# A change to a kernel

A Trainium2 kernel in raw Bass. Each change is traced through the code before it is run; then its result is given, and at the end why.

## The inputs

From the reference program:

~~~python
D_MODEL = 1024
BATCH = 1
SEQ = 512
DEPTH = 2
HEAD_DIM = 64
N_GROUP_HEADS = 4
GROUP_WIDTH = N_GROUP_HEADS * HEAD_DIM
MIX_WIDTH = 4 * GROUP_WIDTH
MLA_Q_RANK = 256
MLA_KV_RANK = 128
MLA_NOPE = 64
MLA_ROPE = 32
MLA_V = 64
SWA_KV_HEADS = 2
SWA_WINDOW = 128
IDX_HEADS = 8
IDX_DIM = 32
DSA_TOPK = 256
FOX_HEADS = 4
D_FF = 4 * D_MODEL
ROPE_THETA = 10000.0
Q_BLOCK = 128
EPS = 1e-6
IN_SPLITS = (
    MLA_Q_RANK, MLA_KV_RANK, MLA_ROPE,
    GROUP_WIDTH, SWA_KV_HEADS * HEAD_DIM, SWA_KV_HEADS * HEAD_DIM,
    GROUP_WIDTH, GROUP_WIDTH, GROUP_WIDTH, IDX_HEADS * IDX_DIM, IDX_DIM, IDX_HEADS,
    GROUP_WIDTH, GROUP_WIDTH, GROUP_WIDTH, FOX_HEADS,
)
IN_WIDTH = sum(IN_SPLITS)
DEPTH_2 = 1
HEADS_PER_GROUP = 8
ATTN_GROUPS = ((128, 1), (512, 4), (2048, 16))
N_GROUPS = len(ATTN_GROUPS)
N_ATTN_HEADS = N_GROUPS * HEADS_PER_GROUP
ATTN_WIDTH = HEADS_PER_GROUP * HEAD_DIM
QKV_WIDTH = N_GROUPS * 3 * ATTN_WIDTH
BLOCK = 128
POOL_WINDOWS = (2, 4, 8, 16)
def setup_inputs(seed=0):
    out = dict(first_inputs(seed))
    for name, value in second_inputs(seed + 1).items():
        if name != "x":
            out[name + "_2"] = value
    return out
def setup_inputs(seed=0):
    import zlib
    import numpy as np
    out = dict(_drawn_inputs(seed))
    spreads = {}
    factors = {'mla_q_norm': 8.0,
     'mla_kv_norm': 6.039,
     'swa_sinks': 8.0,
     'fox_b_f': 2.867,
     'norm_g_2': 3.683,
     'b_ada_2': 8.0,
     'pool_scale_2': 3.308}
    for name, (base, spread) in spreads.items():
        noise = np.random.default_rng([zlib.crc32(name.encode()), seed]).standard_normal(out[name].shape)
        drawn = base * np.exp(spread * noise) if base else spread * noise
        out[name] = __import__('jax').numpy.asarray(drawn.astype(out[name].dtype))
    for name, factor in factors.items():
        out[name] = (out[name] * factor).astype(out[name].dtype)
    return out
~~~

## The kernel

This version passes the check below. Parts that the changes do not touch are left out, as marked.

~~~python
from contextlib import ExitStack
import math
import numpy as np
import concourse.bass as bass
from concourse import mybir
F32 = mybir.dt.float32
F32R = mybir.dt.float32r
BF16 = mybir.dt.bfloat16
ALU = mybir.AluOpType
ACT = mybir.ActivationFunctionType
AX = mybir.AxisListType
P = 128
D_MODEL = 1024
SEQ = 512
DEPTH = 2
TT = SEQ // P
KT = D_MODEL // P
D_FF = 4 * D_MODEL
EPS = 1e-6
TOP_K = 128
HEADS = 4
HD = 64
MLA_ROPE = 32
MLA_QK = 96
ROUNDS = TOP_K // 8
FOX_K = HD + 2
NEG = -1e30
# ... lines 28 to 38 left out
HALF_K = KT // 2
RAW_SLOTS = 4
SPLIT_SLOTS = 2
# ... lines 42 to 45 left out
FFN_JOB = OUT_JOB + 2
FFN_GROUPS = 4
# ... lines 48 to 64 left out
    at, pt = qk_units(0), {}
# ... lines 66 to 79 left out
SM_EXP = 0
LAYER_SM = SM_EXP + 2 * TT
# ... lines 82 to 85 left out
    half = dim // 2
# ... lines 87 to 93 left out
    before = np.where(j > i, 0.0, NEG)
# ... lines 95 to 99 left out
B2_H = 8
B2_HEADS = B2_H * len(B2_WINDOW)
STRIDE = 4
NUM_BUCKETS = 32
SKEW = 3 * P
# ... lines 105 to 109 left out
COL_Z = 3 * 3 * D_ATTN
COL_U = COL_Z + D_ATTN
# ... lines 112 to 128 stand in the diff
assert TOTAL_PIECES % RAW_SLOTS == 0
def unit2(job):
    return UNIT0 + TT * job + TT * max(0, job - BRANCH if job < OUT2 else 2)
def piece2(job):
    return PIECE0 + 2 * job
# ... lines 134 to 136 left out
    return [(g, m, 2 * a, 2, 2 if m else 1) for m in range(TT) for a in range(2)]
# ... lines 138 to 145 stand in the diff
    hot = np.zeros((NUM_BUCKETS + 1, 3, SKEW), np.float32)
    for g, (win, dil) in enumerate(B2_WINDOW):
        step = dil if g < 2 else STRIDE
# ... lines 149 to 168 left out
FIRST_GROUP_PIECE = 2 * FFN_JOB
# ... lines 170 to 176 left out
UNITS_CREDIT, PAIR_CREDIT, IDX_CREDIT = TT, 2, 4
class Steps:
    def __init__(self, eng, sem):
        self.eng, self.sem, self.n = eng, sem, 0
    def done(self, ins):
        self.n += 1
        ins.then_inc(self.sem, 1)
        self.eng.wait_ge(self.sem, self.n)
# ... lines 185 to 187 left out
class Room:
    def __init__(self, nc, at):
        self.nc, self.at = nc, at
    def place(self, name, shape, dt=F32):
        t = self.nc.alloc_sbuf_tensor_at(name, shape, dt, offset=self.at)
        self.at += -(-(2 if dt == BF16 else 4) * math.prod(shape[1:]) // 32) * 32
        return t
def build(nc, A, out):
    ctx = ExitStack()
    with ctx:
        def sem(name):
            return ctx.enter_context(nc.semaphore(name))
        c_rope64 = nc.inline_tensor(rope_tables(HD), "rope64_table")
        c_rope32 = nc.inline_tensor(rope_tables(MLA_ROPE), "rope32_table")
        c_mask = nc.inline_tensor(mask_tables(), "mask_table")
# ... lines 203 to 208 stand in the diff
        raw = base.place("raw", [P, RAW_SLOTS, HALF_K, 512])
        w_hi = base.place("w_hi", [P, SPLIT_SLOTS, HALF_K, 512], F32R)
        w_lo = base.place("w_lo", [P, SPLIT_SLOTS, HALF_K, 512], F32R)
        masks = base.place("masks", [P, 5 * P])
        window, causal, upto = masks[:, 0:2 * P], masks[:, P:2 * P], masks[:, 2 * P:3 * P]
        ones, ident = masks[:, 3 * P:4 * P], masks[:, 4 * P:5 * P]
# ... lines 215 to 219 left out
        sumsq, var, std = (base.place(n, [P, TT]) for n in ("sumsq", "var", "std"))
        rstd, newton, inv_square = (base.place(n, [P, TT]) for n in ("rstd", "newton", "inv_square"))
# ... lines 222 to 227 stand in the diff
        hT_at = base.at
        room = Room(nc, hT_at)
        h_hi, h_lo = room.place("h_hi", [P, KT, SEQ], F32R), room.place("h_lo", [P, KT, SEQ], F32R)
        free_at = room.at
        room = Room(nc, hT_at)
# ... lines 233 to 236 left out
        room = Room(nc, free_at)
# ... lines 238 to 241 left out
        early = Room(nc, room.at)
        cqT, ckvT = early.place("cqT", [P, 2, SEQ]), early.place("ckvT", [P, SEQ])
        rows_v = room.place("rows_v", [P, TT, 512])
# ... lines 245 to 251 stand in the diff
        qiT, kiT = room.place("qiT", [P, 2, SEQ]), room.place("kiT", [P, SEQ])
# ... lines 253 to 260 left out
        room = Room(nc, xn_at)
# ... lines 262 to 280 stand in the diff
        sum_a, sum_b = room.place("sum_a", [P, TT, PACK]), room.place("sum_b", [P, TT, PACK])
        last_at = max(last_at, room.at)
        room = Room(nc, stage_at)
        at_hi, at_lo = room.place("at_hi", [P, 4, SEQ], F32R), room.place("at_lo", [P, 4, SEQ], F32R)
        pt_hi, pt_lo = room.place("pt_hi", [P, 4, SEQ], F32R), room.place("pt_lo", [P, 4, SEQ], F32R)
# ... lines 286 to 297 stand in the diff
        best, part_a, part_b = (room.place(n, [P, TT, B2_H]) for n in ("best", "part_a", "part_b"))
        G = ctx.enter_context(nc.psum_tensor("G", [P, 4, 512], F32))
        S = ctx.enter_context(nc.psum_tensor("S", [P, 4, 512], F32))
# ... lines 301 to 304 left out
        high_ready, low_ready = sem("high_ready"), sem("low_ready")
        pieces_asked = sem("pieces_asked")
        half_used = sem("half_used")
        bank_filled, bank_drained = sem("bank_filled"), sem("bank_drained")
        tr_filled, tr_drained = sem("tr_filled"), sem("tr_drained")
# ... lines 310 to 312 left out
        small_filled, small_drained = sem("small_filled"), sem("small_drained")
# ... lines 314 to 316 left out
        sumsq_ready, var_ready, std_ready, xn_ready, rstd_ready = (
            sem(n) for n in ("sumsq_ready", "var_ready", "std_ready", "xn_ready", "rstd_ready"))
# ... lines 319 to 321 left out
        mix_split = sem("mix_split")
        idx_rows_ready, gate_abs_ready, gate_exp_ready, log_f_ready = (
            sem(n) for n in ("idx_rows_ready", "gate_abs_ready", "gate_exp_ready", "log_f_ready"))
# ... lines 325 to 333 stand in the diff
        combine_max, combine_exp = sem("combine_max"), sem("combine_exp")
        pack_ready, pack_saved, pack_loaded = sem("pack_ready"), sem("pack_saved"), sem("pack_loaded")
        z_rows_ready, sigma_ready, pooled_ready = sem("z_rows_ready"), sem("sigma_ready"), sem("pooled_ready")
# ... lines 337 to 345 stand in the diff
                c0 = {Z_JOB: COL_Z, U_JOB: COL_U, ZP_JOB: COL_ZP, GATE_JOBS: COL_GA, GATE_JOBS + 1: COL_GA + 512,
                      GATE_JOBS + 2: COL_GP, GATE_JOBS + 3: COL_GP + 512}[job]
                w, k0 = A["w_in_2"], half * HALF_K
            elif job < OUT2:
                w, c0, k0 = A["w_pool_br_2"] if half else A["w_attn_br_2"], 512 * (job - BRANCH), 0
            else:
                w, c0, k0 = A["w_out_2"], 512 * (job - OUT2), half * HALF_K
            return w[0, k0 * P:(k0 + HALF_K) * P, c0:c0 + 512].rearrange("(k p) n -> p k n", p=P)
# ... lines 354 to 365 stand in the diff
                (gate_row[:], A["b_ada_2"][0:1, 2 * D_MODEL:3 * D_MODEL].broadcast_to([P, D_MODEL])),
                (pool_gain[:], column(A["pool_scale_2"][0, :])),
# ... lines 368 to 391 stand in the diff
                    sp.wait_ge(pack_saved, 16)
                    sp.dma_start(sum_b[:], merge_dram.rearrange("(t p) c -> p t c", p=P)).then_inc(pack_loaded, 16)
                if job == ZP_JOB:
                    sp.wait_ge(z_rows_ready, 1)
                    sp.dma_start(pool_w[:], A["pool_w_2"][0].rearrange("g c e -> c g e")).then_inc(pool_w_loaded, 16)
            for t in range(TT):
                sp.wait_ge(out_ready, t + 1)
                sp.dma_start(out[0, P * t:P * t + P, :], X[:, t, :]).then_inc(out_saved, 16)
            sp.wait_ge(out_saved, 16 * TT)
# ... lines 401 to 404 left out
        def second_scalar(act, split_high, square_sums, square_roots):
            def ahead(job, half):
                c = 2 * (job + 1) + half
                s = c % RAW_SLOTS
                act.wait_ge(raw_loaded[s], DEPTH * LAYER_LOADS[s] + 16 * (c // RAW_SLOTS + 1))
                if half:
                    act.wait_ge(bank_filled, unit2(job + 1))
                elif BRANCH <= job < OUT2:
                    act.wait_ge(bank_filled, unit2(job) + TT)
                else:
                    act.wait_ge(half_used, DEPTH * LAYER_JOBS + job + 1 - (2 if job >= OUT2 else 0))
                act.activation(w_hi[:, c % SPLIT_SLOTS], raw[:, c % RAW_SLOTS], ACT.Copy).then_inc(high_ready, 1)
            def columns_out(job, place, func=ACT.Copy, scale=1.0):
# ... lines 418 to 442 stand in the diff
                if k >= 2:
                    act.wait_ge(tr_drained, TR2_NORM + k - 1 + PAIR_CREDIT)
                act.activation(h_full[:, k % 2, :], S[:, k % 4, :], ACT.Identity, scale=mod[:, KT + k:KT + k + 1],
                               bias=mod[:, k:k + 1]).then_inc(full_ready, 1)
            for gn, g in enumerate(B2_GROUPS):
# ... lines 448 to 455 stand in the diff
                    it = item_base(g) + i
                    act.wait_ge(neg2_ready, it + 1)
                    for e in range(2):
                        part = own(g, by_tile(g, prob2[:, it % 2, e, :]), blocks)
# ... lines 460 to 489 left out
            for job in range(BRANCH, OUT2 + 1):
                ahead(job, 0)
# ... lines 492 to 506 stand in the diff
                dve.wait_ge(std_ready, root_no + 1)
# ... lines 508 to 540 stand in the diff
                dve.tensor_tensor(h_lo[:, k, :], h_full[:, k % 2, :], h_hi[:, k, :].bitcast(F32),
                                  ALU.subtract).then_inc(tr_drained, 1)
            def row_maxima(g, i):
                it = item_base(g) + i
                _, m, tile0, tiles, blocks = ITEMS2[g][i]
# ... lines 546 to 582 left out
            def combine(no, m_a, d_a, m_b, d_b, last):
# ... lines 584 to 602 left out
                for t in range(TT):
# ... lines 604 to 609 stand in the diff
# ... lines 610 to 686 left out
            for j in range(2):
                for t in range(TT):
# ... lines 689 to 691 left out
                    dve.tensor_tensor(tmp, G[:, t, :], gate_row[:, at], ALU.mult).then_inc(bank_drained, 1)
                    dve.wait_ge(bank_drained, unit2(OUT2 + j) + t + 1 + UNITS_CREDIT)
# ... lines 694 to 736 stand in the diff
                pe.wait_ge(score_drained, SC0 + it + 1)
                q = slice(m, None, STRIDE) if g else slice(P * m, P * m + P)
# ... lines 739 to 771 left out
            for gn, g in enumerate(B2_GROUPS):
                all_drained(QKV + 3 * gn)
# ... lines 774 to 782 stand in the diff
# ... lines 783 to 857 left out
        def _(sp):
            def cols(w, l, half, c0, c1, k0=0):
                rows = slice((k0 + half * HALF_K) * P, (k0 + (half + 1) * HALF_K) * P)
                return w[bass.ds(l, 1), rows, c0:c1].rearrange("l (k p) n -> p (l k) n", p=P)
            def slot_free(value):
                sp.wait_ge(low_ready, value)
                sp.sem_inc(pieces_asked, 1)
            for t in range(TT):
                sp.dma_start(X[:, t, :], A["x"][0, P * t:P * t + P, :]).then_inc(x_loaded, 16)
# ... lines 867 to 873 stand in the diff
# ... lines 874 to 884 left out
                    if c == 1:
                        sp.wait_ge(tr_drained, l * LAYER_TR + PAIR_CREDIT)
                        for dst, src in (
# ... lines 888 to 890 left out
                            (kv_gain[:], A["mla_kv_norm"][bass.ds(l, 1), :].rearrange("l (k p) -> p (l k)", p=P)),
                            (sinks[:], A["swa_sinks"][bass.ds(l, 1), :].broadcast_to([P, HEADS])),
# ... lines 893 to 904 stand in the diff
                        n0, kh = 512 * (job % 2), slice(half * HALF_K, (half + 1) * HALF_K)
# ... lines 906 to 908 left out
                        else:
# ... lines 910 to 915 stand in the diff
# ... lines 916 to 918 left out
            def split_low(number, c):
                pool.wait_ge(high_ready, number + 1)
                for k in range(0, HALF_K, 2):
                    part = slice(k, k + 2)
# ... lines 923 to 925 left out
            def scale_probs(i, done):
                pool.wait_ge(inv_ready, done + (i + 1))
# ... lines 928 to 934 stand in the diff
# ... lines 935 to 945 left out
        def _(act):
# ... lines 947 to 953 left out
            def square_sums(rows, tile_added=None):
                for t in range(TT):
                    if tile_added:
                        tile_added(t)
                    ins = act.activation(rows[:, t, :], X[:, t, :], ACT.Square, accum_out=sumsq[:, t:t + 1])
                ins.then_inc(sumsq_ready, 1)
            def square_roots(root_no):
                act.wait_ge(var_ready, root_no + 1)
                act.activation(std[:], var[:], ACT.Sqrt).then_inc(std_ready, 1)
            def high_T(gain, tr, first=0, end=KT):
                for k in range(first, end):
                    act.wait_ge(tr_filled, tr + (k + 1))
                    scale = 1.0 if gain is None else gain[:, k:k + 1]
                    act.activation(h_hi[:, k, :], S[:, k % 4, :], ACT.Copy, scale=scale).then_inc(hi_ready, 1)
            act.wait_ge(slots_cleared, 1)
            for c in range(2):
# ... lines 970 to 976 stand in the diff
                    c = 2 * (job + 1) + half
                    s = c % RAW_SLOTS
                    upto = loads_upto(c) if job + 1 < FFN_JOB else LOADS_TO_GROUPS[s] + 16
                    split_high(c, l * LAYER_LOADS[s] + upto, jobs + (job + 1))
# ... lines 981 to 1120 left out
        def _(dve):
# ... lines 1122 to 1139 left out
            def normal_rows(norm_no, root_no, rows):
                inverse_norms(norm_no, root_no)
                for t in range(TT):
                    ins = dve.tensor_scalar(rows[:, t, :], X[:, t, :], rstd[:, t:t + 1], None, ALU.mult)
                return ins
# ... lines 1145 to 1162 left out
            dve.wait_ge(x_loaded, 16 * TT)
# ... lines 1164 to 1170 stand in the diff
                    dve.wait_ge(bank_drained, unit + (TT * (job + 1) + UNITS_CREDIT))
                dve.wait_ge(params_loaded, l * 96 + 96)
# ... lines 1173 to 1178 stand in the diff
                dve.tensor_copy(k_idx4[:].rearrange("p t (c d) -> p t c d", c=4), key).then_inc(idx_rows_ready, 1)
# ... lines 1180 to 1304 left out
                for i in range(NI + 2):
# ... lines 1306 to 1318 left out
                    if i == ROUNDS:
                        mark(3)
                        dve.engine_nop().then_inc(heads_ready, 1)
                for k in range(KT):
# ... lines 1323 to 1330 stand in the diff
                        dve.scalar_tensor_tensor(dst, G[:, t, :], factor, dst, ALU.mult, ALU.add).then_inc(bank_drained, 1)
# ... lines 1332 to 1334 left out
                low_T(gain2, l * HI_PER_LAYER + 2 * KT, HALF_K, KT)
# ... lines 1336 to 1344 stand in the diff
                        step.done(dve.tensor_tensor(square[:], relu[:, n % 2, :], relu[:, n % 2, :], ALU.mult))
                        step.done(dve.tensor_copy(u_hi[:, n, :], square[:]))
                        dve.tensor_tensor(u_lo[:, n, :], square[:], u_hi[:, n, :].bitcast(F32),
                                          ALU.subtract).then_inc(hidden_split, 1)
# ... lines 1349 to 1356 stand in the diff
            def three(dst, a_hi, a_lo, b_hi, b_lo, first, last):
                pe.matmul(dst, a_hi, b_hi, start=first, stop=False)
                pe.matmul(dst, a_hi, b_lo, start=False, stop=False)
                return pe.matmul(dst, a_lo, b_hi, start=False, stop=last)
            def product(unit, number, operands, n=512, inputs_ready=None, between=None):
                for half in range(2):
                    if inputs_ready:
                        inputs_ready(half)
                    pe.wait_ge(low_ready, number + (half + 1 + RAW_SLOTS))
                    for t in range(TT):
                        if half == 0:
                            pe.wait_ge(bank_drained, unit + (t + 1))
                        for kk in range(HALF_K):
                            ins = three(G[:, t, 0:n], *operands(t, half * HALF_K + kk, half, kk),
                                        half == 0 and kk == 0, half == 1 and kk == HALF_K - 1)
                        if half:
                            ins.then_inc(bank_filled, 1)
                    if half == 0:
                        ins.then_inc(half_used, 1)
                        if between:
                            between()
# ... lines 1378 to 1380 left out
            def in_columns(hi, lo):
                return lambda t, k, s, kk: (w_hi[:, s, kk, P * t:P * t + P], w_lo[:, s, kk, P * t:P * t + P],
                                            hi[:, k, :], lo[:, k, :])
            def turn_unit(tr, bank, parts):
                pe.wait_ge(tr_drained, tr + 1)
                turn(bank, parts)
# ... lines 1387 to 1393 left out
            def turn_rows(tr, rows_of, first=0, end=KT):
                for k in range(first, end):
                    pe.wait_ge(tr_drained, tr + (max(k - 3, 0) + PAIR_CREDIT))
# ... lines 1397 to 1403 stand in the diff
                    n = PROJ_N[job]
                    product(unit + TT * job, number + 2 * job, in_rows(h_hi, h_lo, n), n, inputs_ready)
                pe.wait_ge(bank_drained, unit + (UNITS_CREDIT + 1 - TT))
                turn_rows(tr + TR_NORM1, x_columns, 0, HALF_K)
# ... lines 1408 to 1413 stand in the diff
                    turn_unit(tr + (TR_IDX + n), S[:, 2 + (TR_IDX + n) % 2, :],
# ... lines 1415 to 1562 left out
    arrays, ins, outs = {}, {}, []
# ... lines 1564 to 1566 left out
        ins[name] = nc.dram_tensor(f"in_{name}_dram", a.shape, _mybir.dt.from_np(a.dtype), kind="ExternalInput").ap()
# ... lines 1568 to 1574 left out
~~~

## The check

Each version is built for the chip and then run in the instruction-level simulator with its race detector on. The run must end, and the outputs must be finite and agree with the reference within bounds. A version can fail by a data race, a semaphore race, a deadlock, NaN or inf, wrong values, a read of memory that it has not written, or a refusal by the build. The simulator fills memory that was never written with NaN and refuses most reads of bytes that still belong to an earlier tile.

## Change 1, to the kernel above

~~~diff
--- before.py
+++ after.py
@@ -112,17 +112,17 @@
 COL_ZP = COL_U + 512
 COL_GA = COL_ZP + 512
 COL_GP = COL_GA + D_MODEL
-ADA = 0
-QKV = 6
-Z_JOB, U_JOB, ZP_JOB = 15, 16, 17
-GATE_JOBS = 18
-BRANCH = 22
-OUT2 = 24
+QKV = 0
+Z_JOB, U_JOB, ZP_JOB = 9, 10, 11
+GATE_JOBS = 12
+BRANCH = 16
+OUT2 = 18
+ADA_TILES = KT // FFN_GROUPS
+ADA_CHUNK = 3 * D_MODEL * ADA_TILES // (2 * TT)
 UNIT0 = DEPTH * LAYER_UNITS
 PIECE0 = DEPTH * LAYER_PIECES
 TR0 = DEPTH * LAYER_TR
-SM2_BIAS = DEPTH * LAYER_SM
-SM2_POOL = SM2_BIAS + B2_HEADS
+SM2_POOL = DEPTH * LAYER_SM
 SC0 = DEPTH * LAYER_SC
 OV0 = DEPTH * LAYER_OV
 TOTAL_PIECES = PIECE0 + 2 * (OUT2 + 2)
@@ -138,8 +138,7 @@
 ITEMS2 = {g: items2(g) for g in B2_GROUPS}
 def item_base(g):
     return sum(len(ITEMS2[x]) for x in B2_GROUPS[:B2_GROUPS.index(g)])
-TR2_MOD = TR0
-TR2_NORM = TR2_MOD + 4
+TR2_NORM = TR0
 TR2_ATT = TR2_NORM + KT
 TR2_Z = TR2_ATT + 2 * sum(len(x) for x in ITEMS2.values())
 def bucket_tables():
@@ -203,6 +202,7 @@
         c_hot = nc.inline_tensor(bucket_tables(), "bucket_table")
         c_count = nc.inline_tensor(count_table(), "count_table")
         skew_dram = nc.dram_tensor("skew_scratch", [B2_HEADS, P, SKEW], F32, kind="Internal").ap()
+        line_dram = nc.dram_tensor("line_scratch", [B2_HEADS, SKEW], F32, kind="Internal").ap()
         merge_dram = nc.dram_tensor("merge_scratch", [SEQ, PACK], F32, kind="Internal").ap()
         base = Room(nc, -(-nc.sbuf_base // 64) * 64)
         X = base.place("X", [P, TT, D_MODEL])
@@ -222,6 +222,7 @@
         m_sumsq, m_var, m_std, m_rstd, m_newton = (
             base.place(n, [P, 2 * TT]) for n in ("m_sumsq", "m_var", "m_std", "m_rstd", "m_newton"))
         top8 = base.place("top8", [P, 8])
+        c_col = base.place("c_col", [P, KT])
         neg_max = base.place("neg_max", [P, 2, 2])
         row_sum, sink_term = base.place("row_sum", [P, 4, 2]), base.place("sink_term", [P, 4, 2])
         inv_sum = base.place("inv_sum", [P, 4, 2])
@@ -245,7 +246,11 @@
         assert early.at <= room.at
         fox_q, fox_k = (room.place(n, [P, TT, HEADS, FOX_K]) for n in ("fox_q", "fox_k"))
         mla_q, mla_k = (room.place(n, [P, TT, HEADS, MLA_QK]) for n in ("mla_q", "mla_k"))
+        early = Room(nc, room.at - 4 * TT * HEADS * MLA_QK)
+        hot, line = early.place("hot", [P, 3, SKEW]), early.place("line", [P, 3, SKEW])
+        rel_row = early.place("rel_row", [P, B2_HEADS])
         mla_v = room.place("mla_v", [P, TT, HEADS * HD])
+        assert early.at <= room.at
         dead_at = room.at
         w_uq, w_ukv = room.place("w_uq", [P, 2, HEADS * MLA_QK]), room.place("w_ukv", [P, HEADS * 2 * HD])
         k_idx4 = room.place("k_idx4", [P, TT, 4 * 32])
@@ -262,19 +267,17 @@
         junk = room.place("junk", [P, TT, D_MODEL])
         u_hi, u_lo = room.place("u_hi", [P, KT, SEQ], F32R), room.place("u_lo", [P, KT, SEQ], F32R)
         relu, square = room.place("relu", [P, 2, SEQ]), room.place("square", [P, SEQ])
+        ada_sum = room.place("ada_sum", [P, 3 * D_MODEL])
+        ada_end = room.at
+        w_ada = Room(nc, free_at).place("w_ada", [P, ADA_TILES, 3 * D_MODEL])
         room = Room(nc, free_at)
         xn2 = room.place("xn2", [P, TT, D_MODEL])
-        cb_hi, cb_lo = room.place("cb_hi", [P, KT, P], F32R), room.place("cb_lo", [P, KT, P], F32R)
+        room = Room(nc, room.at + 8 * D_MODEL)
         h_full = room.place("h_full", [P, 2, SEQ])
-        hot = room.place("hot", [P, 3, SKEW])
-        stage_at = room.at
-        stage = room.place("stage", [P, B2_HEADS, SKEW])
-        rel_wide = room.place("rel_wide", [P, B2_HEADS, P])
         last_at = room.at
         room = Room(nc, free_at)
         qkv = room.place("qkv", [P, 16, SEQ])
-        assert room.at <= stage_at
-        room = Room(nc, stage_at)
+        stage_at = room.at
         bias_far = room.place("bias_far", [P, 2, B2_H, P])
         bias_near = room.place("bias_near", [P, B2_H, 2 * P])
         prob2, probT2 = room.place("prob2", [P, 2, 2, SEQ]), room.place("probT2", [P, 2, 2, SEQ])
@@ -286,12 +289,13 @@
         win = room.place("win", [P, 3, PAD + SEQ])
         pool_w = room.place("pool_w", [P, 4, P])
         assert room.at <= last_at
+        assert ada_end <= last_at
         room = Room(nc, last_at)
         gate_row, gain_row = room.place("gate_row", [P, D_MODEL]), room.place("gain_row", [P, D_MODEL])
-        rel_row = room.place("rel_row", [P, B2_HEADS])
         mod_b, mod = room.place("mod_b", [P, 2 * KT]), room.place("mod", [P, 2 * KT])
-        norm_col, c_col, pool_gain = (
-            room.place(n, [P, k]) for n, k in (("norm_col", KT), ("c_col", KT), ("pool_gain", 4)))
+        norm_col, pool_gain = room.place("norm_col", [P, KT]), room.place("pool_gain", [P, 4])
+        halves = room.place("halves", [P, 2, 2, TT])
+        var2, root2, rstd2, newton2 = (room.place(n, [P, 2, TT]) for n in ("var2", "root2", "rstd2", "newton2"))
         inv_count = room.place("inv_count", [P, len(POOL_WINDOWS), PAD])
         head_max, head_neg, head_sum = (
             room.place(n, [P, 3, TT, B2_H]) for n in ("head_max", "head_neg", "head_sum"))
@@ -325,9 +329,13 @@
         heads_ready = sem("heads_ready")
         rel_used, neg_max_ready, hidden_split = sem("rel_used"), sem("neg_max_ready"), sem("hidden_split")
         dve_step = sem("dve_step")
-        b2_loaded, gain2_loaded, c_ready = sem("b2_loaded"), sem("gain2_loaded"), sem("c_ready")
-        rel_ready, skew_saved, bias_loaded = (
-            sem(n) for n in ("rel_ready", "skew_saved", "bias_loaded"))
+        b2_loaded, gain2_loaded = sem("b2_loaded"), sem("gain2_loaded")
+        rel_ready, line_filled, line_ready, line_saved = (
+            sem(n) for n in ("rel_ready", "line_filled", "line_ready", "line_saved"))
+        skew_saved, bias_loaded = sem("skew_saved"), sem("bias_loaded")
+        c_loaded, ada_loaded, ada_free, ada_ready = (sem(n) for n in ("c_loaded", "ada_loaded", "ada_free", "ada_ready"))
+        mod_filled, mod_taken, scaled_ready = sem("mod_filled"), sem("mod_taken"), sem("scaled_ready")
+        half_squared, xn2_ready = sem("half_squared"), sem("xn2_ready")
         x_scaled, hot_loaded, pool_w_loaded = sem("x_scaled"), sem("hot_loaded"), sem("pool_w_loaded")
         mod_ready, full_ready, neg2_ready, prob2_ready = (
             sem(n) for n in ("mod_ready", "full_ready", "neg2_ready", "prob2_ready"))
@@ -337,9 +345,7 @@
         split_ready, out_ready, out_saved = sem("split_ready"), sem("out_ready"), sem("out_saved")
         block = ctx.enter_context(nc.Block())
         def weights2(job, half):
-            if job < QKV:
-                w, c0, k0 = A["w_ada_2"], 512 * job, half * HALF_K
-            elif job < Z_JOB:
+            if job < Z_JOB:
                 g, s = B2_GROUPS[(job - QKV) // 3], (job - QKV) % 3
                 w, c0, k0 = A["w_in_2"], COL_QKV + (3 * g + s) * D_ATTN, half * HALF_K
             elif job < BRANCH:
@@ -354,12 +360,10 @@
         def skewed(h0, heads, first, width):
             return bass.AP(tensor=skew_dram.tensor, offset=h0 * P * SKEW + P - 1 + first,
                            ap=[[SKEW - 1, P], [P * SKEW, heads], [1, width]])
-        def second_loads(sp):
+        def second_params(sp):
             sp.wait_ge(tr_drained, TR0 + PAIR_CREDIT)
             column = lambda v: v.rearrange("(k p) -> p k", p=P)
             for dst, src in (
-                (c_col[:], column(A["c_2"][0, :])),
-                (rel_row[0:NUM_BUCKETS, :], A["rel_bias_2"]),
                 (gain_row[:], A["final_norm"].unsqueeze(0).broadcast_to([P, D_MODEL])),
                 (norm_col[:], column(A["norm_g_2"][0, :])),
                 (mod_b[:], column(A["b_ada_2"][0, 0:2 * D_MODEL])),
@@ -368,24 +372,20 @@
                 (inv_count[:], c_count[:, :, :]),
             ):
                 sp.dma_start(dst, src, allow_slow_non_contiguous=True).then_inc(b2_loaded, 16)
+        def second_loads(sp):
             for job in range(OUT2 + 2):
                 for half in range(2):
                     c = 2 * job + half
                     sp.wait_ge(low_ready, PIECE0 + c + 1)
                     sp.dma_start(raw[:, c % RAW_SLOTS], weights2(job, half)).then_inc(raw_loaded[c % RAW_SLOTS], 16)
-                if job == 1:
-                    sp.wait_ge(bank_drained, UNIT0 + UNITS_CREDIT)
-                    sp.dma_start(hot[0:NUM_BUCKETS + 1], c_hot[:, :, :]).then_inc(hot_loaded, 16)
                 if job == QKV:
-                    sp.wait_ge(small_drained, SM2_BIAS + B2_HEADS + PAIR_CREDIT)
-                    sp.dma_start(skew_dram.rearrange("h p u -> p h u"), stage[:]).then_inc(skew_saved, 16)
+                    sp.wait_ge(xn2_ready, TT)
+                    for g in (1, 2):
+                        sp.dma_start(bias_far[:, g - 1], skewed(g * B2_H, B2_H, P, P)).then_inc(bias_loaded, 16)
+                    sp.dma_start(bias_near[:], skewed(0, B2_H, 0, 2 * P)).then_inc(bias_loaded, 16)
                     sp.wait_ge(x_scaled, 1)
                     sp.dma_start(gain_row[:], A["final_g_2"].unsqueeze(0).broadcast_to([P, D_MODEL])
                                  ).then_inc(gain2_loaded, 16)
-                    sp.wait_ge(skew_saved, 16)
-                    for g in (1, 2):
-                        sp.dma_start(bias_far[:, g - 1], skewed(g * B2_H, B2_H, P, P)).then_inc(bias_loaded, 16)
-                    sp.dma_start(bias_near[:], skewed(0, B2_H, 0, 2 * P)).then_inc(bias_loaded, 16)
                 if job == QKV + 7:
                     sp.wait_ge(pack_ready, 1)
                     sp.dma_start(merge_dram.rearrange("(p m) c -> p m c", m=STRIDE), sum_a[:]).then_inc(pack_saved, 16)
@@ -418,25 +418,18 @@
                 for t in range(TT):
                     act.wait_ge(bank_filled, unit2(job) + t + 1)
                     act.activation(qkv[:, place + t, :], G[:, t, :], func, scale=scale).then_inc(bank_drained, 1)
-            def bias_rows(job):
-                for h in range(4 * job, 4 * job + 4):
-                    act.wait_ge(small_filled, SM2_BIAS + h + 1)
-                    act.activation(stage[:, h, :], S[:, h % 2, 0:SKEW], ACT.Copy).then_inc(small_drained, 1)
-            square_sums(xn2, lambda t: act.wait_ge(bank_drained, UNIT0 + t + 1))
-            square_roots(DEPTH)
-            ahead(ADA, 0)
-            ahead(ADA, 1)
-            bias_rows(0)
-            ahead(ADA + 1, 0)
-            act.wait_ge(x_scaled, 1)
-            square_sums(xn2)
-            square_roots(DEPTH + 1)
-            ahead(ADA + 1, 1)
-            bias_rows(1)
-            for job in range(2, QKV):
-                ahead(job, 0)
-                ahead(job, 1)
-                bias_rows(job)
+            for half in range(2):
+                at = slice(512 * half, 512 * half + 512)
+                for t in range(TT):
+                    act.wait_ge(scaled_ready, TT * half + t + 1)
+                    for n, rows in enumerate((xn2, X)):
+                        k = 2 * (TT * half + t) + n
+                        if k >= 2:
+                            act.wait_ge(half_squared, k - 1)
+                        act.activation(h_full[:, n, :], rows[:, t, at], ACT.Square,
+                                       accum_out=halves[:, half, n, t:t + 1]).then_inc(half_squared, 1)
+            act.wait_ge(var_ready, DEPTH + 1)
+            act.activation(root2[:], var2[:], ACT.Sqrt).then_inc(std_ready, 1)
             act.wait_ge(mod_ready, 1)
             for k in range(KT):
                 act.wait_ge(tr_filled, TR2_NORM + k + 1)
@@ -448,8 +441,6 @@
                 for s in range(3):
                     job = QKV + 3 * gn + s
                     ahead(job, 0)
-                    if gn == 0 and s == 0:
-                        act.wait_ge(skew_saved, 16)
                     columns_out(job, 4 * s)
                     ahead(job, 1)
                 for i, (_, m, tile0, tiles, blocks) in enumerate(ITEMS2[g]):
@@ -492,15 +483,8 @@
                 ahead(job, 1)
             act.wait_ge(x_scaled, 2)
             square_sums(xn2)
-            square_roots(DEPTH + 2)
+            square_roots(DEPTH + 1)
         def second_vector(dve, step, root, normal_rows):
-            dve.wait_ge(b2_loaded, 8 * 16)
-            wide = c_col[:].unsqueeze(2).broadcast_to([P, KT, P])
-            step.done(dve.tensor_copy(cb_hi[:], wide))
-            dve.tensor_tensor(cb_lo[:], wide, cb_hi[:].bitcast(F32), ALU.subtract).then_inc(c_ready, 1)
-            step.done(dve.memset(rel_row[NUM_BUCKETS:NUM_BUCKETS + 1, :], NEG))
-            dve.tensor_copy(rel_wide[0:NUM_BUCKETS + 1], rel_row[0:NUM_BUCKETS + 1, :].unsqueeze(2).broadcast_to(
-                [NUM_BUCKETS + 1, B2_HEADS, P])).then_inc(rel_ready, 1)
             def scaled_rows(norm_no, root_no):
                 dve.wait_ge(sumsq_ready, norm_no + 1)
                 dve.tensor_scalar(var[:], sumsq[:], 1.0 / D_MODEL, EPS, ALU.mult, ALU.add).then_inc(var_ready, 1)
@@ -508,33 +492,26 @@
                 root(var[:], std[:], rstd[:], newton[:])
                 for t in range(TT):
                     yield dve.scalar_tensor_tensor(X[:, t, :], X[:, t, :], rstd[:, t:t + 1], gain_row[:], ALU.mult, ALU.mult)
-            def take_modulation(job):
-                dve.wait_ge(bank_filled, unit2(job) + TT)
-                if job < 4:
-                    if job >= 2:
-                        dve.wait_ge(tr_filled, TR2_MOD + job - 1)
-                    ins = dve.tensor_copy(h_full[:, job % 2, :], G[:, job, :])
-                else:
-                    at = slice(512 * (job - 4), 512 * (job - 3))
-                    ins = dve.tensor_tensor(gate_row[:, at], G[:, job - 4, :], gate_row[:, at], ALU.add)
-                ins.then_inc(bank_drained, TT)
-            def modulation_columns(job):
-                at = slice(4 * job, 4 * job + 4)
-                dve.wait_ge(tr_filled, TR2_MOD + job + 1)
-                dve.tensor_tensor(mod[:, at], S[:, 2 + job % 2, 0::P], mod_b[:, at], ALU.add).then_inc(tr_drained, 1)
-            for ins in scaled_rows(2 * DEPTH, DEPTH):
-                pass
-            ins.then_inc(x_scaled, 1)
-            dve.wait_ge(x_scaled, 1)
-            take_modulation(0)
-            normal_rows(2 * DEPTH + 1, DEPTH + 1, xn2).then_inc(xn_ready, 1)
-            for job in range(1, QKV):
-                take_modulation(job)
-                if job <= 4:
-                    modulation_columns(job - 1)
-            dve.wait_ge(tr_drained, TR2_NORM + PAIR_CREDIT)
+            dve.wait_ge(half_squared, 4 * TT)
+            total = newton2[:]
+            step.done(dve.tensor_tensor(total, halves[:, 0], halves[:, 1], ALU.add))
+            dve.tensor_scalar(var2[:, 1, :], total[:, 1, :], 1.0 / D_MODEL, EPS, ALU.mult, ALU.add)
+            step.done(dve.tensor_scalar(var2[:, 0, :], total[:, 0, :], 1.0 / D_MODEL, None, ALU.mult))
+            step.done(dve.scalar_tensor_tensor(var2[:, 0, :], var2[:, 1, :], EPS, var2[:, 0, :], ALU.mult, ALU.add))
+            dve.engine_nop().then_inc(var_ready, 1)
+            dve.wait_ge(mod_filled, 1)
+            step.done(dve.tensor_tensor(mod[:], S[:, 3, 0:2 * KT], mod_b[:], ALU.add))
             dve.scalar_tensor_tensor(mod[:, KT:2 * KT], mod[:, KT:2 * KT], 1.0, norm_col[:], ALU.add,
                                      ALU.mult).then_inc(mod_ready, 1)
+            dve.wait_ge(std_ready, DEPTH + 1)
+            root(var2[:], root2[:], rstd2[:], newton2[:])
+            for t in range(TT):
+                dve.tensor_scalar(xn2[:, t, :], xn2[:, t, :], rstd2[:, 0, t:t + 1], None, ALU.mult).then_inc(xn2_ready, 1)
+                if t == 0:
+                    for n in range(2):
+                        at = slice(512 * n, 512 * n + 512)
+                        ins = dve.tensor_tensor(gate_row[:, at], S[:, 1 + n, :], gate_row[:, at], ALU.add)
+                    ins.then_inc(mod_taken, 1)
             for k in range(KT):
                 dve.wait_ge(full_ready, k + 1)
                 step.done(dve.tensor_copy(h_hi[:, k, :], h_full[:, k % 2, :]))
@@ -604,6 +581,9 @@
                     dst = qkv[:, 12 + t, :] if last else sum_a[:, t, ov]
                     ins = dve.tensor_tensor(dst, sum_a[:, t, ov], sum_b[:, t, ov], ALU.add)
                 return ins
+            for t in range(TT):
+                ins = dve.scalar_tensor_tensor(X[:, t, :], X[:, t, :], rstd2[:, 1, t:t + 1], gain_row[:], ALU.mult, ALU.mult)
+            ins.then_inc(x_scaled, 1)
             dve.wait_ge(bias_loaded, 3 * 16)
             for gn, g in enumerate(B2_GROUPS):
                 row_maxima(g, 0)
@@ -694,43 +674,31 @@
                     step.done(dve.tensor_tensor(X[:, t, at], X[:, t, at], tmp, ALU.add))
             dve.engine_nop().then_inc(x_scaled, 1)
             dve.wait_ge(gain2_loaded, 16)
-            for ins in scaled_rows(2 * DEPTH + 2, DEPTH + 2):
+            for ins in scaled_rows(2 * DEPTH, DEPTH + 1):
                 ins.then_inc(out_ready, 1)
         def second_tensor(pe, three, product, in_rows, in_columns, turn_rows, turn_unit):
             def all_drained(job):
                 pe.wait_ge(bank_drained, unit2(job) + UNITS_CREDIT)
             def every_fourth(hi, lo):
                 return lambda t, k, s, kk: (hi[:, k, t::STRIDE], lo[:, k, t::STRIDE], w_hi[:, s, kk, :], w_lo[:, s, kk, :])
-            pe.wait_ge(c_ready, 1)
-            all_drained(ADA)
-            for job in range(QKV):
-                if job >= 4:
-                    all_drained(job - 3)
-                for half in range(2):
-                    pe.wait_ge(low_ready, piece2(job) + half + 1 + RAW_SLOTS)
-                    for kk in range(HALF_K):
-                        k = half * HALF_K + kk
-                        ins = three(G[:, job % 4, :], cb_hi[:, k, :], cb_lo[:, k, :], w_hi[:, half, kk, :],
-                                    w_lo[:, half, kk, :], k == 0, k == KT - 1)
-                    if half:
-                        ins.then_inc(bank_filled, TT)
-                    else:
-                        ins.then_inc(half_used, 1)
-                if job == 0:
-                    pe.wait_ge(hot_loaded, 16)
-                    pe.wait_ge(rel_ready, 1)
-                for h in range(4 * job, 4 * job + 4):
-                    pe.wait_ge(small_drained, SM2_BIAS + h + 1)
-                    pe.matmul(S[:, h % 2, 0:SKEW], rel_wide[0:NUM_BUCKETS + 1, h, :], hot[0:NUM_BUCKETS + 1, h // B2_H, :],
-                              start=True, stop=True).then_inc(small_filled, 1)
-                if 1 <= job <= 4:
-                    all_drained(job)
-                    turn_unit(TR2_MOD + job - 1, S[:, 2 + (job - 1) % 2, :],
-                              lambda t: h_full[:, (job - 1) % 2, P * t:P * t + P])
-            pe.wait_ge(xn_ready, 1)
-            pe.wait_ge(small_drained, SM2_BIAS + B2_HEADS + PAIR_CREDIT)
-            turn_rows(TR2_NORM, lambda k, t: xn2[:, t, P * k:P * k + P])
-            pe.wait_ge(tr_drained, TR2_NORM + KT + PAIR_CREDIT)
+            pe.wait_ge(ada_ready, 1)
+            for k in range(2 * KT):
+                pe.matmul(S[:, 3, k:k + 1], ada_sum[:, P * k:P * k + P], ones[:, 0:1], start=True, stop=True)
+            for n in range(2):
+                at = slice(2 * D_MODEL + 512 * n, 2 * D_MODEL + 512 * n + 512)
+                ins = pe.matmul(S[:, 1 + n, :], ones, ada_sum[:, at], start=True, stop=True)
+            ins.then_inc(mod_filled, 1)
+            pe.wait_ge(tr_drained, TR2_NORM + PAIR_CREDIT)
+            pe.wait_ge(mod_ready, 1)
+            for t in range(TT):
+                pe.wait_ge(xn2_ready, t + 1)
+                for k in range(HALF_K):
+                    if t == 0 and k == 1:
+                        pe.wait_ge(mod_taken, 1)
+                    ins = pe.transpose(S[:, k, P * t:P * t + P], xn2[:, t, P * k:P * k + P], ident)
+                    if t == TT - 1:
+                        ins.then_inc(tr_filled, 1)
+            turn_rows(TR2_NORM, lambda k, t: xn2[:, t, P * k:P * k + P], HALF_K, KT)
             def give_scores(g, i):
                 it = item_base(g) + i
                 _, m, tile0, tiles, blocks = ITEMS2[g][i]
@@ -774,9 +742,9 @@
                 for s in range(3):
                     job = QKV + 3 * gn + s
                     rows = every_fourth(h_hi, h_lo) if g else in_rows(h_hi, h_lo)
-                    product(unit2(job), piece2(job), rows if s == 2 else in_columns(h_hi, h_lo))
+                    ready = (lambda half: pe.wait_ge(tr_drained, TR2_NORM + HALF_K * (half + 1) + PAIR_CREDIT)) if job == QKV else None
+                    product(unit2(job), piece2(job), rows if s == 2 else in_columns(h_hi, h_lo), inputs_ready=ready)
                 all_drained(QKV + 3 * gn + 3)
-                pe.wait_ge(small_drained, SM2_BIAS + B2_HEADS + PAIR_CREDIT)
                 n = len(ITEMS2[g])
                 give_scores(g, 0)
                 for i in range(n):
@@ -867,7 +835,7 @@
             sp.dma_start(masks[:], c_mask[:, :]).then_inc(const_loaded, 16)
             sp.dma_start(rope64[:], c_rope64[:, :, :, :]).then_inc(const_loaded, 16)
             sp.dma_start(rope32[:], c_rope32[:, :, :, :]).then_inc(const_loaded, 16)
-            with sp.Fori(0, DEPTH) as l:
+            for l in range(DEPTH):
                 number = l * LAYER_PIECES
                 for c in range(FIRST_GROUP_PIECE):
                     job, half, slot = c // 2, c % 2, c % RAW_SLOTS
@@ -893,12 +861,24 @@
                             (gate_bias[:], A["fox_b_f"][bass.ds(l, 1), :].broadcast_to([P, HEADS])),
                         ):
                             sp.dma_start(dst, src, allow_slow_non_contiguous=True).then_inc(params_loaded, 16)
+                    if c == 3 and l == 0:
+                        sp.dma_start(hot[0:NUM_BUCKETS + 1], c_hot[:, :, :]).then_inc(hot_loaded, 16)
+                        sp.dma_start(rel_row[0:NUM_BUCKETS, :], A["rel_bias_2"]).then_inc(hot_loaded, 16)
+                        sp.dma_start(c_col[:], A["c_2"][0, :].rearrange("(k p) -> p k", p=P),
+                                     allow_slow_non_contiguous=True).then_inc(c_loaded, 16)
+                    if c == 6 and l == 0:
+                        sp.wait_ge(line_ready, 1)
+                        sp.dma_start(line_dram.rearrange("(g h) u -> h g u", h=B2_H), line[0:B2_H]).then_inc(line_saved, 16)
+                    if c == FIRST_GROUP_PIECE - 1 and l == 0:
+                        sp.wait_ge(line_saved, 16)
+                        sp.dma_start(skew_dram, line_dram.unsqueeze(1).broadcast_to([B2_HEADS, P, SKEW])
+                                     ).then_inc(skew_saved, 16)
                     if c == 7:
                         sp.dma_start(w_uq[:], A["mla_w_uq"][bass.ds(l, 1), :, :].rearrange("l (k p) n -> p (l k) n", p=P)
                                      ).then_inc(mla_w_loaded, 16)
                         sp.dma_start(w_ukv[:], A["mla_w_ukv"][bass.ds(l, 1), :, :].rearrange("l p n -> p (l n)")
                                      ).then_inc(mla_w_loaded, 16)
-                with sp.Fori(0, FFN_GROUPS) as g:
+                def group_loads(g):
                     for c in range(2 * GROUP_JOBS):
                         job, half, slot = c // 2, c % 2, c % RAW_SLOTS
                         slot_free(number + (g * (2 * GROUP_JOBS) + (FIRST_GROUP_PIECE + c + 1)))
@@ -910,6 +890,19 @@
                             src = A["w_down"].rearrange("l (g k p) n -> l g p k n", p=P, g=FFN_GROUPS)[
                                 bass.ds(l, 1), bass.ds(g, 1), :, kh, n0:n0 + 512].rearrange("l g p k n -> p (l g k) n")
                         sp.dma_start(raw[:, slot], src).then_inc(raw_loaded[slot], 16)
+                        if c == 4 and l == DEPTH - 1:
+                            sp.wait_ge(ada_free, g + 1)
+                            rows = slice(ADA_TILES * g * P, ADA_TILES * (g + 1) * P)
+                            sp.dma_start(w_ada[:], A["w_ada_2"][0, rows, :].rearrange("(k p) n -> p k n", p=P)
+                                         ).then_inc(ada_loaded, 16)
+                if l == DEPTH - 1:
+                    for g in range(FFN_GROUPS):
+                        group_loads(g)
+                        if g == 0:
+                            second_params(sp)
+                else:
+                    with sp.Fori(0, FFN_GROUPS) as g:
+                        group_loads(g)
             second_loads(sp)
         @block.gpsimd
         def _(pool):
@@ -928,7 +921,7 @@
                 part = prob[:, i % 2, :, 0:P * len(key_tiles(i))]
                 inverse = inv_sum[:, i % 4, :].unsqueeze(2).broadcast_to([P, 2, part.shape[2]])
                 pool.tensor_tensor(part, part, inverse, ALU.mult).then_inc(prob_scaled, 1)
-            with pool.Fori(0, DEPTH) as l:
+            for l in range(DEPTH):
                 number = l * LAYER_PIECES
                 for c in range(2 * OUT_JOB + 2):
                     split_low(number + c, c)
@@ -970,7 +963,7 @@
                 act.wait_ge(raw_loaded[c], 16)
                 act.activation(w_hi[:, c], raw[:, c], ACT.Copy).then_inc(high_ready, 1)
             act.wait_ge(x_loaded, 16 * TT)
-            with act.Fori(0, DEPTH) as l:
+            for l in range(DEPTH):
                 unit, tr, small, jobs = l * LAYER_UNITS, l * LAYER_TR, l * LAYER_SM, l * LAYER_JOBS
                 item0, turns = l * NI, l * LAYER_TURNS
                 def ahead(job, half):
@@ -1164,7 +1157,7 @@
             dve.wait_ge(const_loaded, 48)
             dve.tensor_copy(ident_few[:], ident)
             dve.tensor_copy(window_few[:], window)
-            with dve.Fori(0, DEPTH) as l:
+            for l in range(DEPTH):
                 unit, tr, small, item0 = l * LAYER_UNITS, l * LAYER_TR, l * LAYER_SM, l * NI
                 turns, evens = l * LAYER_TURNS, l * HALF_TURNS
                 def stored(job):
@@ -1173,6 +1166,10 @@
                 low_T(gain1, l * HI_PER_LAYER)
                 inverse_norms(l * 2, l)
                 dve.engine_nop().then_inc(rstd_ready, 1)
+                if l == 0:
+                    dve.memset(rel_row[NUM_BUCKETS:NUM_BUCKETS + 1, :], NEG).then_inc(rel_ready, 1)
+                    dve.wait_ge(line_filled, 1)
+                    dve.tensor_copy(line[0:B2_H], S[0:B2_H, 0:3, 0:SKEW]).then_inc(line_ready, 1)
                 stored(JOB_IDX)
                 rotate(lambda t: rows_idx[:, t, 0:288].rearrange("p (h d) -> p h d", h=9), rope32, 9, 16)
                 key = rows_idx[:, :, 256:288].unsqueeze(2).broadcast_to([P, TT, 4, 32])
@@ -1323,8 +1320,8 @@
                     dve.wait_ge(hi_ready, l * HI_PER_LAYER + (KT + k + 1))
                     dve.tensor_tensor(h_lo[:, k, :], mixed("ABCD"[k // 2], k % 2), h_hi[:, k, :].bitcast(F32),
                                       ALU.subtract).then_inc(mix_split, 1)
-                def add_to_x(first_unit, col, scale=None):
-                    for t in range(TT):
+                def add_to_x(first_unit, col, scale=None, tiles=range(TT)):
+                    for t in tiles:
                         dve.wait_ge(bank_filled, first_unit + (t + 1))
                         dst = X[:, t, 512 * col:512 * col + 512]
                         factor = 1.0 if scale is None else scale[:, t:t + 1]
@@ -1336,9 +1333,10 @@
                 step.done(mean_squares(l * 2 + 1))
                 step.done(dve.reciprocal(inv_square[:], var[:]))
                 step.restart()
-                with dve.Fori(0, FFN_GROUPS) as g:
+                def group(g):
                     unit_g = unit + g * (TT * GROUP_JOBS)
                     hidden = l * LAYER_HIDDEN + g * HIDDEN_UNITS
+                    last = l == DEPTH - 1
                     for n in range(HIDDEN_UNITS):
                         dve.wait_ge(bank_drained, unit_g + (TT * FFN_JOB + n + 1 + UNITS_CREDIT))
                         dve.wait_ge(hidden_split, hidden + (n + PAIR_CREDIT))
@@ -1349,8 +1347,40 @@
                     for j in range(2):
                         first = unit_g + TT * (FFN_JOB + 2 + j)
                         dve.wait_ge(bank_drained, first + UNITS_CREDIT)
-                        add_to_x(first, j, inv_square)
+                        for t in range(TT):
+                            if last:
+                                add_modulation(g, TT * j + t)
+                            add_to_x(first, j, inv_square, [t])
+                            if last and g == FFN_GROUPS - 1:
+                                if t == 0 and j == 0:
+                                    dve.wait_ge(b2_loaded, 6 * 16)
+                                dve.wait_ge(bank_drained, first + (t + 1 + UNITS_CREDIT))
+                                at = slice(512 * j, 512 * j + 512)
+                                dve.tensor_tensor(xn2[:, t, at], X[:, t, at], gain_row[:, at], ALU.mult
+                                                  ).then_inc(scaled_ready, 1)
                     step.restart()
+                def add_modulation(g, n):
+                    if n == 0:
+                        dve.wait_ge(ada_loaded, 16 * (g + 1))
+                    tile, part = n * ADA_TILES // (2 * TT), n % (2 * TT // ADA_TILES)
+                    at = slice(ADA_CHUNK * part, ADA_CHUNK * part + ADA_CHUNK)
+                    k = ADA_TILES * g + tile
+                    step.done(dve.scalar_tensor_tensor(ada_sum[:, at], w_ada[:, tile, at], c_col[:, k:k + 1], ada_sum[:, at],
+                                                       ALU.mult, ALU.add))
+                    if n == 2 * TT - 1:
+                        if g < FFN_GROUPS - 1:
+                            dve.engine_nop().then_inc(ada_free, 1)
+                        else:
+                            dve.engine_nop().then_inc(ada_ready, 1)
+                if l == DEPTH - 1:
+                    dve.wait_ge(c_loaded, 16)
+                    step.done(dve.memset(ada_sum[:], 0.0))
+                    dve.engine_nop().then_inc(ada_free, 1)
+                    for g in range(FFN_GROUPS):
+                        group(g)
+                else:
+                    with dve.Fori(0, FFN_GROUPS) as g:
+                        group(g)
             second_vector(dve, step, inverse_root, normal_rows)
         @block.tensor
         def _(pe):
@@ -1397,7 +1427,7 @@
                     turn(S[:, k % 4, :], lambda t: rows_of(k, t))
             pe.wait_ge(const_loaded, 48)
             pe.wait_ge(x_loaded, 16 * TT)
-            with pe.Fori(0, DEPTH) as l:
+            for l in range(DEPTH):
                 unit, tr, small, item0 = l * LAYER_UNITS, l * LAYER_TR, l * LAYER_SM, l * NI
                 number, turns, halves = l * LAYER_PIECES, l * LAYER_TURNS, l * HALF_TURNS
                 def project(job, inputs_ready=None):
@@ -1408,6 +1438,14 @@
                 pe.wait_ge(bank_drained, unit + UNITS_CREDIT)
                 turn_rows(tr + TR_NORM1, x_columns, HALF_K, KT)
                 project(JOB_IDX, lambda half: pe.wait_ge(tr_drained, tr + (TR_NORM1 + HALF_K * (half + 1) + PAIR_CREDIT)))
+                if l == 0:
+                    pe.wait_ge(hot_loaded, 32)
+                    pe.wait_ge(rel_ready, 1)
+                    for g in range(3):
+                        ins = pe.matmul(S[0:B2_H, g, 0:SKEW], rel_row[0:NUM_BUCKETS + 1, B2_H * g:B2_H * g + B2_H],
+                                        hot[0:NUM_BUCKETS + 1, g, :], start=True, stop=True)
+                    ins.then_inc(line_filled, 1)
+                    pe.wait_ge(line_ready, 1)
                 project(JOB_A)
                 pe.wait_ge(idx_rows_ready, l + 1)
                 for n in range(3):
~~~

### Trace

1. Hunks in order.
 - Constants: the ADA jobs go, QKV becomes 0, OUT2 becomes 18. `ADA_TILES` = 8/4 = 2 and `ADA_CHUNK` = 3·1024·2/8 = 768. `TR2_NORM` = `TR0`.
 - DRAM: `line_dram` is new.
 - SBUF: `c_col` moves to base. `hot`, `line`, `rel_row` lie over `mla_k`/`mla_v`. `ada_sum` follows `square`. `w_ada` starts at `free_at`, and so does `xn2`. `stage` and `rel_wide` go. `halves`, `var2` and similar are new.
 - Semaphores: line_*, ada_*, mod_*, `scaled_ready`, `half_squared`, `xn2_ready` are added. `c_ready` goes.
 - SP: `second_params` is split off, bias loads now follow `xn2_ready`, and both waits on `skew_saved` (SP's and ACT's) are removed.
 - ACT: half-row square sums into `halves`, one Sqrt.
 - DVE: modulation comes from S banks 1, 2, 3, and the X scaling is later.
 - PE: matmuls of `ada_sum` with `ones`, transposes of `xn2` by row tile.
 - Layer loops become Python loops. In layer 0 a line is built in S banks 0 to 2. In the last layer the DVE adds modulation and writes `xn2` inside group 3.

2. Overlay of `hot`, `line`, `rel_row`. The start is that of `mla_k`, 4·4·4·96 = 6144 bytes. `hot` takes 0 to 4608, `line` 4608 to 9216, `rel_row` 9216 to 9312. `mla_k` plus `mla_v` (4096) ends at 10240, so the assert holds.

3. Line production. PE waits `hot_loaded` 32 and `rel_ready` 1. K is 33, lhsT is [33, 8], rhs [33, 384], and the outputs are 8 partitions in banks 0, 1, 2. Is S still being read? `project(JOB_IDX, ...)` has waited for `tr_drained` through all eight turns, which closes it. DVE copies after `line_filled`, and PE waits `line_ready` before `JOB_A`. SP waits `line_ready` at c = 6, while `JOB_IDX` needs pieces 0 and 1 only, so no cycle appears. Row 32 of `rel_row` comes from the memset and rows 0 to 31 from the DMA.

4. When is `line` free for `mla_k`/`mla_v`? Its reader is `sp.dma_start(line_dram..., line[0:B2_H]).then_inc(line_saved, 16)`. The only wait is on SP, at `c == FIRST_GROUP_PIECE - 1`. The writers of `mla_k` are in left-out lines. Those are unchanged and cannot name the new `line_saved`. They may wait `mla_w_loaded`, raised by later DMAs on the same queue. The Trainium skill's DMA page says completion is not FIFO per issuing engine, so that might not order them. The exact writer is unseen, so this stays a strong suspicion.

5. `skew_dram`. Written by `sp.dma_start(skew_dram, line_dram.unsqueeze(1)...).then_inc(skew_saved, 16)` in layer 0. Read by `bias_far`/`bias_near` loads in `second_loads` after `sp.wait_ge(xn2_ready, TT)`. The removed lines are `sp.wait_ge(skew_saved, 16)` and `act.wait_ge(skew_saved, 16)`, and no new one appears. `xn2_ready` comes from DVE, which has not waited on `skew_saved`. By the DMA page's section on two DMAs through one engine, a reader needs the first DMA's semaphore. No wait on `skew_saved` therefore stands between the DRAM write and read.

6. Group loads of `w_ada`. For g = 0, SP waits `ada_free` 1, raised after the memset of `ada_sum`. For g = 1, 2, 3 it waits 2, 3, 4, raised at n = 7 of groups 0, 1, 2. DVE waits `ada_loaded` 16, 32, 48, 64. The counts match.

7. Chunks of `add_modulation`. `tile` = n·2//8, giving 0 for n = 0 to 3 and 1 for n = 4 to 7. `part` = n % 4. Bytes read from `free_at`:
 - n = 0: 0 to 3072
 - n = 1: 3072 to 6144
 - n = 2: 6144 to 9216
 - n = 3: 9216 to 12288
 - n = 4: 12288 to 15360

8. In group 3 the same t-loop then writes `xn2[:, t, at]`. `xn2` has rows of 4096 bytes and also starts at `free_at`: `w_ada = Room(nc, free_at).place(...)` is followed at once by `room = Room(nc, free_at)` and `xn2 = room.place(...)`. Writes for j = 0:
 - t = 0: 0 to 2048, already read.
 - t = 1: 4096 to 6144, already read.
 - t = 2: 8192 to 10240. Bytes 9216 to 10240 belong to part 3, read only at n = 3.
 - t = 3: 12288 to 14336, inside the chunk read at n = 4.

9. Does anything order or excuse this? The t = 2 writer is `dve.tensor_tensor(xn2[:, t, at], ...).then_inc(scaled_ready, 1)`. The next DVE instruction is the `scalar_tensor_tensor` reading `w_ada[:, 0, 2304:3072]`. No DVE wait on `scaled_ready` stands between, and only ACT waits on it. The Vector page says DRAIN does not make a same-engine read after write safe. So this is an unordered access pair, certain on every schedule. Even if ordered, columns 2304 to 2560 of `ada_sum` for k = 6 would take X times gain in place of weights, as would columns 0 to 512 for k = 7. Those values would be finite and wrong.

10. PE at the start of the second part. The S bank 3 columns are single start/stop groups, and clearing bits leaves the earlier columns' data. `ones` times `ada_sum` gives the partition sums. Bank 3 is reused after `mod_ready`. Banks 1 and 2 are reused after `mod_taken`, which DVE raises following `xn2_ready` 1, so no deadlock.

11. ACT squares. k runs 0 to 15, with `half_squared` k − 1 before each reuse of `h_full[:, n]`. DVE waits 16 = 4·TT. The eps scaling works out as var2[1]·EPS + mean of the scaled rows, matching a norm of the normalized row. `b2_loaded` waits 96, against eight former loads less two.

12. Weighing. Nothing stops the build or hangs on the printed lines. The `xn2` write over unread `w_ada` followed by a DVE read without a wait is certain. The `skew_dram` pair lacks its wait, and `line` under `mla_k` probably does too. The wrong values would show only at the final comparison, after the race detector has met these pairs. The forecast is a data race, with wrong values as the fallback.

Verdict before the run: it fails with a data race (chance of passing: 4 in 100).

### Result

The version read memory that it had not written, or went out of bounds.

~~~text
RuntimeError: Attempt to read data for sbuf tensor w_ada_122 (id: 79) accessed memory that's potentially conflicting with
  - xn2_123 (line 191, 
~~~

## Trying a fix

Steps 8 and 9 found this: the refused read of `w_ada_122` is `add_modulation` in group 3, on bytes then written as `xn2_123`; "line 191" is where `place` allocates `xn2`, and the message is cut after it. The repair must finish those reads first. Step 5's missing wait on `skew_saved` is mended too.

~~~diff
--- before.py
+++ after.py
@@ -381,4 +381,5 @@
                 if job == QKV:
                     sp.wait_ge(xn2_ready, TT)
+                    sp.wait_ge(skew_saved, 16)
                     for g in (1, 2):
                         sp.dma_start(bias_far[:, g - 1], skewed(g * B2_H, B2_H, P, P)).then_inc(bias_loaded, 16)
@@ -1345,9 +1346,12 @@
                         dve.tensor_tensor(u_lo[:, n, :], square[:], u_hi[:, n, :].bitcast(F32),
                                           ALU.subtract).then_inc(hidden_split, 1)
+                    if last and g == FFN_GROUPS - 1:
+                        for n in range(2 * TT):
+                            add_modulation(g, n)
                     for j in range(2):
                         first = unit_g + TT * (FFN_JOB + 2 + j)
                         dve.wait_ge(bank_drained, first + UNITS_CREDIT)
                         for t in range(TT):
-                            if last:
+                            if last and g < FFN_GROUPS - 1:
                                 add_modulation(g, TT * j + t)
                             add_to_x(first, j, inv_square, [t])
~~~

All eight chunks of group 3 are read, each with its `step.done` wait, before the first `xn2` write. The load they await needs `ada_free` 4 from group 2 and an early piece split, so no cycle appears; the counts of `ada_free` and `ada_ready` stay. The skew wait is met in layer 0. What remains is hidden risk: `line` under `mla_k` and `mla_v`, and `h_full` over unseen neighbours while group 3 still runs. Passing is somewhat more likely than not. Chance of passing: 62 in 100.

The patched version passed the check.

The pass bears out that the read after the write is gone: the two tiles still share bytes, but all eight reads of group 3 precede the first `xn2` write, a cure in this check (not run on a chip). It gives up their interleaving with that group's `add_to_x`. Writing all of `xn2` after call n = 7 should also do, by the code (not run). "on bytes then written" reverses the order: the refused read followed the write. The forecast's worry about "unseen neighbours" rested on left-out lines.

## Why change 1 failed

The deciding rule is the check's own: most reads of bytes that belong to another tile are refused. Before the change no `w_ada` lay at `free_at`, and `xn2` was first written by ACT after its own layer loop, tile by tile after `act.wait_ge(bank_drained, UNIT0 + t + 1)`. On a chip the harm (not run) would be the finite wrong values of step 9, by the code, though without a wait some of those reads may still get the old weights.

The trace in hindsight. Steps 7 to 9 reached the overlap with the right bytes. The forecast failed in step 12: "The wrong values would show only at the final comparison, after the race detector has met these pairs." It was assumed that the detector speaks first. The check states that the simulator "refuses most reads of bytes that still belong to an earlier tile", and the read at n = 3, by the name `w_ada`, of bytes just written as `xn2` is such a misplaced read. A wait between that write and that read would not mend it; the read has to come before the write, or the two tiles need separate bytes. Step 9 itself noted that ordering would leave it wrong, yet step 12 ranked the missing wait first.

By the printed lines the wait on `skew_saved` was indeed missing, and the failing run stopped without reporting it. The patched version adds `sp.wait_ge(skew_saved, 16)` before the bias loads, but no run shows what its absence alone would do. Step 4's suspicion about `line` is not confirmed: the patched version leaves those lines as they are and passes, which does not settle the chip.

To carry over. When one loop consumes a buffer in chunks and fills another placed on the same bytes, tabulate both byte ranges per trip. If bytes are read under the old name after they were written under the new one, with no new write under the old name between, this check refuses most such reads, whatever waits stand between.
